# A change to a kernel

A Trainium2 kernel in raw Bass. Each change is traced through the code before it is run; then its result is given, and at the end why.

## The inputs

From the reference program:

~~~python
D_MODEL = 2048
BATCH = 1
SEQ = 256
DEPTH = 1
MEM_LEN = 256
A_HEAD_DIM = 128
A_HEADS = D_MODEL // 256
A_KV_HEADS = A_HEADS // 4
A_GROUP = A_HEADS // A_KV_HEADS
WINDOW = 128
BLOCK = 128
N_BUCKETS = 32
MAX_DISTANCE = 128
B_HEADS = D_MODEL // 512
B_KEY_DIM = 64
B_VAL_DIM = 128
GATE_RANK = 16
GATE_TAU = 16.0
GLA_CHUNK = 16
C_WIDTH = D_MODEL // 4
C_BLOCKS = 4
C_BLOCK_DIM = C_WIDTH // C_BLOCKS
CONV_WIDTH = 4
CONV_LEFT = 2
LRU_C = 8.0
X_HEADS = 4
X_HEAD_DIM = D_MODEL // X_HEADS
D_FF = 4 * D_MODEL
EPS = 1e-6
NEG_INF = -1e30
A_Q = A_HEADS * A_HEAD_DIM
A_KV = A_KV_HEADS * A_HEAD_DIM
B_QK = B_HEADS * B_KEY_DIM
B_V = B_HEADS * B_VAL_DIM
SPLIT_SIZES = (A_Q, A_KV, A_KV, B_QK, B_QK, B_V, B_V, GATE_RANK, GATE_RANK, C_WIDTH, C_WIDTH)
D_IN = sum(SPLIT_SIZES)
D_MIX = A_Q + B_V + C_WIDTH
kernel_name = 'hymba_style_parallel_hybrid_encoder'
~~~

The reference program's inputs, by name, type and shape:

~~~text
x: float32 [1, 256, 2048]
mem: float32 [1, 256, 2048]
rel_bias: float32 [32, 8]
w_in: float32 [1, 2048, 4128]
w_out: float32 [1, 2048, 2048]
attn_sink: float32 [1, 8]
gla_w2_f: float32 [1, 16, 256]
gla_b2_f: float32 [1, 256]
gla_w2_b: float32 [1, 16, 256]
gla_b2_b: float32 [1, 256]
gla_norm: float32 [1, 512]
conv_w: float32 [1, 4, 512]
conv_b: float32 [1, 512]
lru_wa: float32 [1, 2, 4, 128, 128]
lru_ba: float32 [1, 2, 512]
lru_wx: float32 [1, 2, 4, 128, 128]
lru_bx: float32 [1, 2, 512]
lru_lambda: float32 [1, 2, 512]
xq: float32 [1, 2048, 2048]
xk: float32 [1, 2048, 2048]
xv: float32 [1, 2048, 2048]
xo: float32 [1, 2048, 2048]
w_up: float32 [1, 2048, 8192]
w_down: float32 [1, 8192, 2048]
norm_mix_pre: float32 [1, 2048]
norm_mix_post: float32 [1, 2048]
norm_mem: float32 [1, 2048]
norm_x_pre: float32 [1, 2048]
norm_x_post: float32 [1, 2048]
norm_ff_pre: float32 [1, 2048]
norm_ff_post: float32 [1, 2048]
~~~

## The kernel

This version passes the check below. Parts that the changes do not touch are left out, as marked.

~~~python
import math
from contextlib import ExitStack
import numpy as np
import concourse.bass as bass
from concourse import mybir
F32 = mybir.dt.float32
F32R = mybir.dt.float32r
U8 = mybir.dt.uint8
ALU = mybir.AluOpType
ACT = mybir.ActivationFunctionType
AX_X = mybir.AxisListType.X
P = 128
SEQ = 256
MEM = 256
D = 2048
D_IN = 4128
D_FF = 8192
TT = SEQ // P
KC = D // P
NB = 512
# ... lines 21 to 25 left out
B_HEADS, B_KEY, B_VAL, RANK, TAU = 4, 64, 128, 16, 16.0
C_BLKS, TAPS, CONV_LEFT, LRU_C = 4, 4, 2, 8.0
X_HEADS, X_DIM = 4, 512
COL_AQ, COL_AK, COL_BQ, COL_BV, COL_BG, COL_Z, COL_CX, COL_CY = 0, 1024, 1536, 2048, 2560, 3072, 3104, 3616
IN_BLOCKS = [COL_CX, COL_CY, COL_AK, COL_AQ, COL_AQ + NB, COL_BQ, COL_BV, COL_BG]
BLK_K, BLK_V, BLK_OUT, BLK_V_LAST, BLK_Q, BLK_XO, BLK_MLP = 8, 12, 15, 19, 20, 24, 28
QUARTERS = 4
U_OUT, U_Q, U_XO, U_MLP = UPB * BLK_OUT, UPB * BLK_Q, UPB * BLK_XO, UPB * BLK_MLP
UPQ = 8 * UPB
HALF = NB // 2
LEAD, PE_LEAD = UPB + 2, UPB
# ... lines 37 to 43 stand in the diff
REL = 2 * SEQ - 1
LEVELS = 8
def block_chunk(u):
    v = u - UPB * BLK_XO
# ... lines 48 to 56 left out
def block_end(b):
    return UPB * (b + 1) - (2 if isinstance(b, int) and b == BLK_XO else 0)
def constants():
    ident = np.eye(P, dtype=np.float32)
# ... lines 61 to 71 left out
def build_program(nc, t, out):
    ctx = ExitStack()
    with ctx:
        def sb(name, shape, dt=F32):
            return ctx.enter_context(nc.sbuf_tensor(name, shape, dt))
        def sem(name):
            return ctx.enter_context(nc.semaphore(name))
# ... lines 79 to 82 left out
        stage = sb("stage", [P, 2, TT, NB])
        KTr = sb("KTr", [P, KC * MEM])
        Vr = sb("Vr", [P, TT * D])
        M = sb("M", [P, 11264])
        Abuf = sb("Abuf", [P, 2048])
        ident = sb("ident", [P, P])
# ... lines 89 to 95 left out
        def view(tensor, at, *shape):
            n = math.prod(shape)
            v = tensor[:, at:at + n]
            if len(shape) == 1:
                return v
            names = "abc"[:len(shape)]
            return v.rearrange(f"p ({' '.join(names)}) -> p {' '.join(names)}", **dict(zip(names, shape)))
        x_in = view(KTr, 0, TT, D)
        gate_w = view(KTr, 0, 2, 2 * C_BLKS, P)
        bias = view(KTr, 0, A_HEADS, SEQ + P)
        KT = view(KTr, 0, KC, MEM)
        mem_in = view(Vr, 0, TT, D)
        hf = view(Vr, 0, C_BLKS, SEQ)
# ... lines 109 to 120 stand in the diff
        wz_raw = view(M, 9216, KC, 32)
# ... lines 122 to 129 stand in the diff
        rows = Abuf[0:N_ROWS, 0:P]
        qx, PTx, Px = view(Abuf, 0, 4, SEQ), view(Abuf, 1024, TT, SEQ), view(Abuf, 1536, TT, SEQ)
        ssq0, sd0, rs0 = sm[:, 0:4], sm[:, 4:8], sm[:, 8:12]
        ssp = sm[:, 12:20].rearrange("p (t n) -> p t n", t=TT)
        vp, sp_, rp = sm[:, 20:22], sm[:, 22:24], sm[:, 24:26]
        ssn, vn, rn = sm[:, 26:28], sm[:, 28:30], sm[:, 30:32]
        rq, rbq = sm[:, 32:34], sm[:, 34:36]
# ... lines 137 to 139 left out
        def col(name, i):
            return prm[:, ROWS[name][0] + i:ROWS[name][0] + i + 1]
        gp = ctx.enter_context(nc.psum_tensor("gp", [P, 2, TT, NB], F32))
        tp = ctx.enter_context(nc.psum_tensor("tp", [P, 4, NB], F32))
        tpair = tp[:, :, :].rearrange("p (a b) (c n) -> p a (b c) n", a=2, c=2)
        toep = nc.dram_tensor("toep", [P * A_HEADS * REL], F32, kind="Internal").ap()
        raw_landed = [sem(f"raw_landed{i}") for i in range(RING)]
        hi_ready, lo_ready, unit_done = sem("hi_ready"), sem("lo_ready"), sem("unit_done")
        blk_evac = sem("blk_evac")
        sq_read = sem("sq_read")
        x_landed = [sem(f"x_landed{j}") for j in range(UPB)]
        mem_landed = [sem(f"mem_landed{j}") for j in range(4)]
        ident_landed, rows_landed, wz_landed = (sem(n) for n in ("ident_landed", "rows_landed", "wz_landed"))
        row0_landed = sem("row0_landed")
        rel_landed, masks_landed, sink_landed, w2_landed = (sem(n) for n in ("rel_landed", "masks_landed", "sink_landed", "w2_landed"))
        gatew_landed, toep_written, bias_landed = sem("gatew_landed"), sem("toep_written"), sem("bias_landed")
        x_again, gain_landed, out_stored = sem("x_again"), sem("gain_landed"), sem("out_stored")
# ... lines 157 to 162 stand in the diff
        mT, mT_hi, mT_lo = sem("mT"), sem("mT_hi"), sem("mT_lo")
        wz_hi, wz_lo, z_mm, z_ready, zT_mm, zT_ready = (sem(n) for n in ("wz_hi", "wz_lo", "z_mm", "z_ready", "zT_mm", "zT_ready"))
        ssq_done, var_done, sd_done, rs_done = sem("ssq_done"), sem("var_done"), sem("sd_done"), sem("rs_done")
        blk_T, blk_copied = sem("blk_T"), sem("blk_copied")
        blk_half = sem("blk_half")
        lam_u, lam_e, lam_done = sem("lam_u"), sem("lam_e"), sem("lam_done")
        c_conv, c_gate, c_sig, c_tanh, c_a = (sem(n) for n in ("c_conv", "c_gate", "c_sig", "c_tanh", "c_a"))
        c_frac, c_root, c_scan, cy_gelu, oc_ready, oc_hi, oc_lo = (sem(n) for n in ("c_frac", "c_root", "c_scan", "cy_gelu", "oc_ready", "oc_hi", "oc_lo"))
# ... lines 171 to 177 stand in the diff
        q_T, q_copied, q_copied2, x_scores, x_max, x_exp, x_prob, x_T, x_PT, x_pv, x_hi, x_lo = (sem(n) for n in (
            "q_T", "q_copied", "q_copied2", "x_scores", "x_max", "x_exp", "x_prob", "x_T", "x_PT", "x_pv", "x_hi", "x_lo"))
        y_zero, h_sq, h_T, h_hi, h_lo, y_sq, y_out = (sem(n) for n in ("y_zero", "h_sq", "h_T", "h_hi", "h_lo", "y_sq", "y_out"))
        dve_step = sem("dve_step")
        DVE_TILES, POOL_TILES = ((0, 0), (1, 0), (2, 0), (3, 0), (3, 1)), ((0, 1), (1, 1), (2, 1))
# ... lines 183 to 188 stand in the diff
        @block.sync
        def _(sp):
            def load_unit(w, row, column, u):
                sp.dma_start(raw[:, u % RING], w[bass.ds(row, 2 * P), bass.ds(column, NB)]
# ... lines 193 to 208 left out
            for c in range(RING, UPB):
# ... lines 210 to 212 left out
                sp.dma_start(mem_in[:, :, NB * j:NB * (j + 1)], mem_d[:, :, NB * j:NB * (j + 1)]).then_inc(mem_landed[j], 16)
# ... lines 214 to 221 left out
            for u in range(U_XO, U_XO + 2 * UPB):
                b, c = block_chunk(u)
                sp.wait_ge(lo_ready, u - RING + 1)
                load_unit(t["xo"], 2 * P * c, (b - BLK_XO) * NB, u)
            with sp.Fori(2, D // NB) as n:
                load_block(t["xo"], BLK_XO + n, 0, n * NB)
            with sp.Fori(0, QUARTERS) as q:
                for n in range(4):
                    load_block(t["w_up"], BLK_MLP + 8 * q + n, 0, q * D + n * NB)
                for n in range(4):
                    load_block(t["w_down"], BLK_MLP + 8 * q + 4 + n, q * D, n * NB)
            for i, (j, tok) in enumerate(DVE_TILES):
                sp.wait_ge(y_out, i + 1)
                store(sp, j, tok)
# ... lines 236 to 253 stand in the diff
            pool.wait_ge(xT_lo, KC)
            pool.wait_ge(ssq_done, 2)
            for i, name in enumerate(("lru_wa", "lru_wx")):
                pool.dma_start(gate_w[:, i], t[name].rearrange("s g i j -> i (s g) j")).then_inc(gatew_landed, 16)
            pool.wait_ge(c_gate, 4)
            pool.wait_ge(toep_written, 16)
# ... lines 260 to 266 stand in the diff
                    pool.wait_ge(b_mm, 1)
# ... lines 268 to 276 stand in the diff
            pool.dma_start(gain, t["norm_mix_post"].partition_broadcast(P)).then_inc(gain_landed, 16)
            pool.wait_ge(blk_evac, BLK_OUT + 4)
            pool.dma_start(gain, t["norm_x_post"].partition_broadcast(P)).then_inc(gain_landed, 16)
            pool.wait_ge(blk_evac, BLK_XO + 4)
# ... lines 281 to 283 left out
            for i, (j, tok) in enumerate(POOL_TILES):
                pool.wait_ge(y_scaled, i + 1)
                v = Y[:, tok, NB * j:NB * (j + 1)]
                nc.gpsimd.tensor_tensor(v, v, X[:, tok, NB * j:NB * (j + 1)], ALU.add).then_inc(y_sum, 1)
        @block.tensor
        def _(pe):
            def unit(b, u, c, par, Xh, Xl):
                if c == 0 and not (isinstance(b, int) and b < 2):
                    pe.wait_ge(blk_evac, b - 1)
# ... lines 293 to 297 left out
                for kk in range(2):
                    kc = 2 * c + kk
                    for tok in range(TT):
# ... lines 301 to 304 left out
                        mm = pe.matmul(o, xl, whi[:, st, kk, :], start=False, stop=(kc == KC - 1))
                mm.then_inc(unit_done, 1)
            def transpose_block(src, pair, done, chunks=4):
                for i in range(chunks):
                    for tok in range(TT):
                        mm = pe.transpose(tpair[:, pair, i, tok * P:(tok + 1) * P], src[:, tok, i * P:(i + 1) * P], ident[:, :])
                mm.then_inc(done, 1)
            def transpose_half(src, h, tok, done):
                for i in range(2):
                    at = HALF * h + i * P
                    mm = pe.transpose(half_bank(h)[:, i, tok * P:(tok + 1) * P], src[:, tok, at:at + P], ident[:, :])
# ... lines 316 to 333 left out
            def z_product():
# ... lines 335 to 337 left out
                for kc in range(KC):
# ... lines 339 to 341 left out
                    mm = pe.matmul(o, wl, XAh[:, kc, :], start=False, stop=(kc == KC - 1))
                mm.then_inc(z_mm, 1)
            def gates(i, s, kind):
# ... lines 345 to 350 left out
                for g in range(C_BLKS):
                    mm = pe.matmul(tpair[:, 1, g, :], gate_w[:, kind, s * C_BLKS + g, :], xc[:, g, :], start=True, stop=True)
                mm.then_inc(c_gate, 1)
            def attn_scores(i):
# ... lines 355 to 359 left out
                pe.wait_ge(blk_copied, 4 + g)
                for h in range(4):
                    mm = pe.matmul(tpair[:, 1, h, :], qT[:, 4 * g + h, blk * P:(blk + 1) * P], kT[:, g, :], start=True, stop=True)
                mm.then_inc(a_scores, 1)
            def attn_transpose(i):
                pe.wait_ge(a_prob, i + 1)
                for kt in range(2):
                    for h in range(4):
                        mm = pe.transpose(tp[:, 2 + kt, h * P:(h + 1) * P], Sb[:, h, kt * P:(kt + 1) * P], ident[:, :])
                mm.then_inc(a_T, 1)
            def attn_pv(i):
                g = i // 2
                pe.wait_ge(a_PT, i + 1)
                pe.wait_ge(a_PT2, i + 1)
                for kt in range(2):
                    mm = pe.matmul(tp[:, 2, :], av[:, kt, g * P:(g + 1) * P], PTb[:, kt, :], start=(kt == 0), stop=(kt == 1))
                mm.then_inc(a_pv, 1)
# ... lines 377 to 403 stand in the diff
                pe.wait_ge(b_cross, 1)
                pe.wait_ge(blk_evac, 7)
                for it in range(TT):
                    for h in range(B_HEADS):
                        pair, hh = h // 2, h % 2
                        o = tp[:, it, h * B_VAL:(h + 1) * B_VAL]
                        pe.matmul(o, ATd[:, hh, 2 * it + pair, :], bv[:, it, h * B_VAL:(h + 1) * B_VAL], start=True, stop=False)
                        mm = pe.matmul(o, ATx[:, hh, 2 * (1 - it) + pair, :], bv[:, 1 - it, h * B_VAL:(h + 1) * B_VAL],
                                       start=False, stop=True)
                mm.then_inc(b_o, 1)
            def cross_scores(n):
                pe.wait_ge(q_copied, n + 1)
                pe.wait_ge(q_copied2, n + 1)
                if n > 0:
                    pe.wait_ge(x_lo, 2 * n)
                for tok in range(TT):
                    for f in range(4):
                        mm = pe.matmul(tp[:, 2, tok * MEM:(tok + 1) * MEM], qx[:, f, tok * P:(tok + 1) * P], KT[:, 4 * n + f, :],
                                       start=(f == 0), stop=(f == 3))
                mm.then_inc(x_scores, 1)
            def cross_transpose(n):
                pe.wait_ge(x_prob, 2 * (n + 1))
                for mt in range(2):
                    for tok in range(TT):
                        mm = pe.transpose(tp[:, 3, mt * SEQ + tok * P:mt * SEQ + (tok + 1) * P], Px[:, tok, mt * P:(mt + 1) * P], ident[:, :])
                mm.then_inc(x_T, 1)
            def cross_pv(n):
                pe.wait_ge(x_PT, n + 1)
                for f in range(4):
                    for mt in range(2):
                        mm = pe.matmul(tpair[:, 1, f, :], Vt[:, mt, n * X_DIM + f * P:n * X_DIM + (f + 1) * P], PTx[:, mt, :],
                                       start=(mt == 0), stop=(mt == 1))
                mm.then_inc(x_pv, 1)
# ... lines 437 to 442 left out
            for u in range(U_MLP):
# ... lines 444 to 448 left out
                elif u == U_OUT:
# ... lines 450 to 452 left out
                elif b in (BLK_XO, BLK_XO + 1) and c % 2 == 0:
# ... lines 454 to 456 left out
                Xh, Xl = (XBh, XBl) if BLK_K <= b < BLK_OUT or b == BLK_V_LAST or b >= BLK_XO else (XAh, XAl)
                unit(b, u, c, b % 2, Xh, Xl)
                if U_Q - 6 <= u < U_Q + 2:
                    next_half(0, u - (U_Q - 6))
# ... lines 461 to 467 stand in the diff
                if u == 8:
                    pe.wait_ge(rel_landed, 32)
                    pe.matmul(tp[0:A_HEADS, 2, 0:REL], rel_tab[:, :], onehot, start=True, stop=True).then_inc(rel_mm, 1)
                if u in (9, 13, 17, 21):
# ... lines 472 to 477 left out
                    transpose_block(mem_in[:, :, NB * j:NB * (j + 1)], 1, mT)
                if u % 8 == 1 and 1 <= u // 8 <= 6:
                    j = u // 8 - 1
                    pe.wait_ge(blk_evac, j + 1)
                    if j == 0:
                        pe.wait_ge(z_raw, 1)
                    if j == 1:
                        pe.wait_ge(zT_ready, 1)
                    if j == 5:
# ... lines 487 to 504 stand in the diff
                        gates(i, s, kind)
                for i in range(4):
                    if u == 39 + 11 * i:
                        attn_scores(i)
                    if u == 45 + 11 * i:
                        attn_transpose(i)
                    if u == 48 + 11 * i:
                        attn_pv(i)
# ... lines 513 to 523 stand in the diff
                        gla_level(lv)
                if u == 87:
                    gla_out()
                if u == 94:
                    pe.wait_ge(b_norm, 2)
                    transpose_block(obuf, 0, b_T)
                for j, at in enumerate((83, 86, 89, 97)):
                    if u == at:
                        pe.wait_ge(blk_evac, BLK_K + j + 1)
                        if j == 0:
                            pe.wait_ge(a_out, 4)
                        else:
                            pe.wait_ge(blk_copied, 6 + j)
                        transpose_block(stage[:, j % 2], 1, blk_T)
                for n in range(X_HEADS):
                    u0 = U_Q + UPB * n
                    if u == u0 + 9:
                        pe.wait_ge(blk_evac, BLK_Q + n + 1)
# ... lines 542 to 578 left out
        def _(act):
# ... lines 580 to 626 left out
            for u in range(U_MLP):
# ... lines 628 to 635 left out
                if u in (6, 7, 20, 21):
# ... lines 637 to 645 left out
                    src = (x_in if i < 2 else mem_in)[:, i % 2, :]
# ... lines 647 to 664 left out
                for s, (at_r, at_i, at_root) in enumerate(((29, 32, 34), (37, 40, 42))):
                    if u in (at_r, at_i):
# ... lines 667 to 671 left out
                        dst, bname = ((g1, "lru_ba"), (g2, "lru_bx"))[kind]
                        for g in range(C_BLKS):
                            ins = nc.scalar.activation(dst[:, g, :], tpair[:, 1, g, :], ACT.Sigmoid, bias=col(bname, s * C_BLKS + g))
                        ins.then_inc(c_sig, 1)
                    if u == at_r + 1:
                        act.wait_ge(c_sig, 2 * s + 1)
                        act.wait_ge(lam_done, 2)
                        for g in range(C_BLKS):
                            ins = nc.scalar.activation(g3[:, g, :], g1[:, g, :], ACT.Tanh,
                                                       scale=lru_nc[:, s * C_BLKS + g:s * C_BLKS + g + 1])
                        ins.then_inc(c_tanh, 1)
                    if u == at_r + 2:
                        act.wait_ge(c_tanh, s + 1)
                        for g in range(C_BLKS):
                            ins = nc.scalar.activation(g1[:, g, :], g1[:, g, :], ACT.Exp,
                                                       scale=lru_c[:, s * C_BLKS + g:s * C_BLKS + g + 1])
                        ins.then_inc(c_a, 1)
# ... lines 689 to 691 left out
                for i in range(4):
# ... lines 693 to 698 left out
                    if u == 50 + 11 * i:
# ... lines 700 to 702 left out
                        nc.scalar.copy(PTb[:, 0, :], tp[:, 2, :]).then_inc(a_PT, 1)
                    if u == 53 + 11 * i:
                        g, blk = i // 2, i % 2
                        act.wait_ge(a_pv, i + 1)
                        nc.scalar.copy(qT[:, 4 * g:4 * g + 4, blk * P:(blk + 1) * P],
                                       tp[:, 2, :].rearrange("p (h n) -> p h n", h=4)).then_inc(a_out, 1)
                if u == 52:
                    act.wait_ge(la_t, 5)
# ... lines 711 to 717 stand in the diff
                    if u == 56 + 4 * lv:
# ... lines 719 to 731 stand in the diff
                    act.wait_ge(blk_evac, 8)
                    nc.scalar.activation(bg, bg, ACT.Silu).then_inc(b_silu, 1)
                if u == 89:
                    act.wait_ge(b_mm, 1 + LEVELS)
                    nc.scalar.copy(ATx.rearrange("p h a n -> p (h a n)"), tp[:, 0:2, :].rearrange("p h n -> p (h n)")).then_inc(b_cross, 1)
                if u == 92:
                    act.wait_ge(b_o, 1)
                    act.wait_ge(oa_lo, 2)
                    nc.scalar.activation(obuf, tp[:, 0:2, :], ACT.Square).then_inc(b_sq, 1)
# ... lines 741 to 743 left out
                if u == 99:
                    act.wait_ge(b_T, 1)
                    for i in range(4):
                        nc.scalar.activation(XAh[:, 8 + i, :], tpair[:, 0, i, :], ACT.Copy, scale=col("gla_norm", i)).then_inc(ob_hi, 1)
                if u == 70:
                    act.wait_ge(oc_ready, 1)
                    nc.scalar.copy(XAh[:, 12:16, :], hf).then_inc(oc_hi, 1)
                if u in (87, 88):
                    g = u - 87
                    act.wait_ge(a_out, 4)
                    nc.scalar.copy(XAh[:, 4 * g:4 * g + 4, :], qT[:, 4 * g:4 * g + 4, :]).then_inc(oa_hi, 1)
# ... lines 755 to 762 stand in the diff
                        nc.scalar.copy(KT[:, 4 * j:4 * j + 2, :], tpair[:, 1, 0:2, :]).then_inc(blk_half, 1)
                for n in range(4):
                    if u == U_OUT + UPB * n + 11:
                        block_square(BLK_OUT + n, n, 0)
# ... lines 767 to 776 left out
                for n in reversed(range(X_HEADS)):
                    u0 = U_Q + UPB * n
                    if u == u0 + 13:
                        act.wait_ge(q_T, n + 1)
                        nc.scalar.copy(qx[:, 0:2, :], tpair[:, 0, 0:2, :]).then_inc(q_copied, 1)
# ... lines 782 to 845 left out
        def _(dve):
            steps = [0]
            def own(ins):
                steps[0] += 1
                ins.then_inc(dve_step, 1)
                dve.wait_ge(dve_step, steps[0])
# ... lines 852 to 861 left out
            def evac(b, dst, scale, lo_col=0, hi_col=NB, done=True):
                dve.wait_ge(unit_done, block_end(b))
                for tok in range(TT):
                    ins = nc.vector.tensor_scalar(dst[:, tok, :], gp[:, b % 2, tok, lo_col:hi_col], scale[:, tok:tok + 1], None, ALU.mult)
                if done:
                    ins.then_inc(blk_evac, 1)
            def gain_block(b, n, k):
# ... lines 869 to 872 left out
                for tok in (1, 0):
                    if tok == 0:
                        dve.wait_ge(sq_read, 8 * k + 2 * n + 1)
                    ins = nc.vector.tensor_tensor(Y[:, tok, NB * n:NB * (n + 1)], gp[:, b % 2, tok, :], gain[:, NB * n:NB * (n + 1)], ALU.mult)
# ... lines 877 to 916 left out
            for u in range(U_MLP):
# ... lines 918 to 933 left out
                for i, at in enumerate((9, 23)):
                    pair = slice(2 * i, 2 * i + 2)
# ... lines 936 to 946 left out
                if u == 12:
                    dve.wait_ge(z_mm, 1)
                    nc.vector.tensor_copy(zf, tp[0:2 * RANK, 0, 0:SEQ]).then_inc(z_raw, 1)
                if u == 17:
                    dve.wait_ge(z_T, 1)
                    for tok in range(TT):
                        nc.vector.tensor_scalar(zs[:, tok, :], tp[:, tok, 0:32], rs0[:, tok:tok + 1], None, ALU.mult).then_inc(z_ready, 1)
                if u == 12:
                    dve.wait_ge(rel_mm, 1)
                    nc.vector.tensor_copy(relv, tp[0:A_HEADS, 2, 0:REL]).then_inc(rel_ready, 1)
                if u == 13:
# ... lines 958 to 961 left out
                    own(nc.vector.tensor_tensor(s, s, e, ALU.mult))
                    own(nc.vector.tensor_tensor(s2, s, s, ALU.mult))
                    own(nc.vector.tensor_scalar(q4, s2, 1.0 / 17, None, ALU.mult))
                    for odd in (15, 13, 11, 9, 7, 5, 3):
                        own(nc.vector.scalar_tensor_tensor(out=q4, in0=q4, scalar=1.0 / odd, in1=s2, op0=ALU.add, op1=ALU.mult))
                    own(nc.vector.scalar_tensor_tensor(out=s, in0=q4, scalar=1.0, in1=s, op0=ALU.add, op1=ALU.mult))
                    own(nc.vector.tensor_scalar(s2, lam, -1.0, 0.0, ALU.mult, ALU.max))
                    own(nc.vector.scalar_tensor_tensor(out=s, in0=s, scalar=2.0, in1=s2, op0=ALU.mult, op1=ALU.add))
                    nc.vector.tensor_scalar(lru_c, s, -LRU_C, None, ALU.mult).then_inc(lam_done, 1)
                    nc.vector.tensor_scalar(lru_nc, s, LRU_C, None, ALU.mult).then_inc(lam_done, 1)
                if u in (14, 18, 22, 26):
                    j = (u - 14) // 4
# ... lines 974 to 990 stand in the diff
                        dve.wait_ge(blk_half, j + 1)
# ... lines 992 to 999 stand in the diff
                        dve.wait_ge(blk_copied, 1)
                    w = [col("conv_w", tap * C_BLKS + g) for tap in range(TAPS)]
                    own(nc.vector.tensor_scalar(xc[:, g, :], cx[:, g, :], w[CONV_LEFT], col("conv_b", g), ALU.mult, ALU.add))
                    for tap in range(TAPS):
# ... lines 1004 to 1006 left out
                        t0, t1 = max(0, -d), SEQ - max(0, d)
                        ins = nc.vector.scalar_tensor_tensor(out=xc[:, g, t0:t1], in0=cx[:, g, t0 + d:t1 + d], scalar=w[tap],
                                                             in1=xc[:, g, t0:t1], op0=ALU.mult, op1=ALU.add)
                        if g == C_BLKS - 1 and tap == TAPS - 1:
                            ins.then_inc(c_conv, 1)
# ... lines 1012 to 1015 left out
                for s, at in enumerate((31, 39)):
# ... lines 1017 to 1019 left out
                    if u == at + 1:
                        nc.vector.scalar_tensor_tensor(out=g3, in0=g4, scalar=1.0, in1=g3, op0=ALU.add, op1=ALU.mult).then_inc(c_frac, 1)
# ... lines 1022 to 1036 left out
                if u == 46:
                    dve.wait_ge(cy_gelu, 1)
                    nc.vector.tensor_tensor(hf, hf, cy, ALU.mult).then_inc(oc_ready, 1)
                for i in range(4):
                    g, blk = i // 2, i % 2
                    if u == 44 + 11 * i:
# ... lines 1043 to 1046 left out
                        for half in range(2):
                            h0 = 4 * g + 2 * half
                            ins = nc.vector.scalar_tensor_tensor(
# ... lines 1050 to 1052 left out
                        own(nc.vector.reduce_max(mx, Sb, AX_X))
                        own(nc.vector.tensor_tensor(mx, mx, sinkb[:, 4 * g:4 * g + 4], ALU.max))
                        nc.vector.tensor_scalar(nm, mx, -1.0, None, ALU.mult).then_inc(a_max, 1)
                        nc.vector.tensor_tensor(dsk, sinkb[:, 4 * g:4 * g + 4], mx, ALU.subtract).then_inc(a_max, 1)
                    if u == 46 + 11 * i:
                        dve.wait_ge(a_exp, 5 * (i + 1))
                        own(nc.vector.tensor_tensor(den, den, es, ALU.add))
                        own(nc.vector.reciprocal(rden, den))
                        nc.vector.tensor_tensor(Sb, Sb, rden.unsqueeze(2).to_broadcast([P, 4, SEQ]), ALU.mult).then_inc(a_prob, 1)
                    if u == 50 + 11 * i:
                        dve.wait_ge(a_T, i + 1)
# ... lines 1064 to 1105 stand in the diff
                        for hh in range(2):
                            ins = nc.vector.copy_predicated(ATd[:, hh], masks[:, lv:lv + 1, :].to_broadcast([P, 4, P]),
                                                            tp[:, hh, :].rearrange("p (a n) -> p a n", a=4))
                        ins.then_inc(b_AT, 1)
                if u == 93:
                    dve.wait_ge(b_sq, 1)
                    own(nc.vector.reduce_sum(sm_b[:, 0:8], obuf.rearrange("p t (h e) -> p (t h) e", e=B_VAL), AX_X))
                    nc.vector.tensor_scalar(sm_b[:, 0:8], sm_b[:, 0:8], 1.0 / B_VAL, EPS, ALU.mult, ALU.add).then_inc(b_var, 1)
                if u == 95:
                    dve.wait_ge(b_sd, 1)
                    own(nc.vector.reciprocal(sm_b[:, 8:16], sm_b[:, 0:8]))
                    for it in range(TT):
                        ins = nc.vector.tensor_tensor(obuf[:, it].rearrange("p (h e) -> p h e", e=B_VAL),
# ... lines 1119 to 1122 left out
                    for it in range(TT):
                        nc.vector.tensor_tensor(obuf[:, it], obuf[:, it], bg[:, it], ALU.mult).then_inc(b_norm, 1)
                if u == 70:
                    dve.wait_ge(oc_hi, 1)
                    nc.vector.tensor_tensor(XAl[:, 12:16, :], hf, XAh[:, 12:16, :].bitcast(F32), ALU.subtract).then_inc(oc_lo, 1)
# ... lines 1128 to 1287 left out
~~~

## The check

Each version is built for the chip and then run in the instruction-level simulator with its race detector on. The run must end, and the outputs must be finite and agree with the reference within bounds. A version can fail by a data race, a semaphore race, a deadlock, NaN or inf, wrong values, a read of memory that it has not written, or a refusal by the build. The simulator fills memory that was never written with NaN and refuses most reads of bytes that still belong to an earlier tile. The race detector takes semaphore waits and drains, with what follows from them, as order. Queue order serves between TensorE's matmuls and transposes, except in the row-tile case below; on another engine it does not order a compute instruction's write after an earlier compute instruction's read, whatever the distance. It also counts as data races, when nothing orders them, two engines on one PSUM bank and 32-partition quadrant, reads included; two matmuls from different row tiles of one tiling mode into one bank and quadrant; and two Pool instructions in which different Q7 cores both read or both write the same 16 partitions, the cores being counted from each operand's start partition. A wait on an engine's compute instruction covers its earlier compute instructions. Most reads of SBUF or PSUM bytes last written under another tensor's name are refused, padding included.

## Change 1, to the kernel above

~~~diff
--- before.py
+++ after.py
@@ -37,7 +37,7 @@
 ROWS, _at = {}, 0
 for _name, _n in (("norm_mix_pre", 16), ("norm_mem", 16), ("norm_x_pre", 16), ("norm_ff_pre", 16), ("gla_norm", 4),
                   ("conv_w", 16), ("conv_b", 4), ("lru_ba", 8), ("lru_bx", 8), ("lru_lambda", 8),
-                  ("gla_b2_f", 2), ("gla_b2_b", 2)):
+                  ("gla_b2", 4)):
     ROWS[_name] = (_at, _n)
     _at += _n
 N_ROWS = _at
@@ -109,12 +109,13 @@
         ATd, ATx = view(Vr, 1024, 2, 4, P), view(Vr, 2048, 2, 4, P)
         Vt = view(Vr, 0, TT, D)
         cy, xc, g1, g2, g3 = (view(M, 1024 * i, C_BLKS, SEQ) for i in range(5))
-        sums = view(M, 0, 4, 512)
+        sums = view(M, 0, 2, 1024)
         decay = view(M, 2048, 2, 512)
-        qk = view(M, 3072, 4, 512)
+        qk = view(M, 3072, 2, 1024)
         zt, ze = view(M, 3072, 4, SEQ), view(M, 4096, 4, SEQ)
         qT, kT, av = view(M, 5120, A_HEADS, SEQ), view(M, 7168, A_KV, SEQ), view(M, 7680, TT, 256)
-        bqk, bv, bg = view(M, 8192, 4, SEQ), view(M, 9216, TT, NB), view(M, 10240, TT, NB)
+        bq, bk = view(M, 8192, 4, SEQ), view(Vr, 3072, 4, SEQ)
+        bv, bg = view(M, 9216, TT, NB), view(M, 10240, TT, NB)
         masks_raw = view(M, 5120, LEVELS - 1, P)
         obuf = view(M, 5120, TT, NB)
         relv = M[0:A_HEADS, 8192:8192 + REL]
@@ -122,8 +123,8 @@
         zs = view(M, 9728, TT, 32)
         zf = M[0:2 * RANK, 9792:9792 + SEQ]
         onehot = M[0:N_BUCKETS + 1, 10240:10240 + REL]
-        w2 = M[0:RANK, 10752:10752 + 512].rearrange("p (s n) -> p s n", s=2)
-        zT = M[0:RANK, 9216:9216 + 512].rearrange("p (s n) -> p s n", s=2)
+        w2 = M[0:2 * RANK, 10752:10752 + 512].rearrange("p (h n) -> p h n", h=B_HEADS)
+        zT = M[0:2 * RANK, 9216:9216 + SEQ]
         X, Y, gain = view(M, 0, TT, D), view(M, 4096, TT, D), view(M, 8192, D)
         Sb, PTb = view(Abuf, 0, 4, SEQ), view(Abuf, 1024, 2, NB)
         cx = view(Abuf, 1024, C_BLKS, SEQ)
@@ -157,6 +158,7 @@
         tab_set = sem("tab_set")
         tok1_gained = sem("tok1_gained")
         y_added, rp_final, y_scaled, y_sum = (sem(n) for n in ("y_added", "rp_final", "y_scaled", "y_sum"))
+        bk_T, bk_half, bk_copied = (sem(n) for n in ("bk_T", "bk_half", "bk_copied"))
         z_raw, z_T = sem("z_raw"), sem("z_T")
         prm_T, prm_ready, rel_mm, rel_ready = sem("prm_T"), sem("prm_ready"), sem("rel_mm"), sem("rel_ready")
         xT, xT_hi, xT_lo = sem("xT"), sem("xT_hi"), sem("xT_lo")
@@ -171,7 +173,7 @@
         a_scores, a_max, a_exp, a_prob, a_T, a_PT, a_pv, a_out = (sem(n) for n in ("a_scores", "a_max", "a_exp", "a_prob", "a_T", "a_PT", "a_pv", "a_out"))
         a_PT2, oa_hi, oa_lo = sem("a_PT2"), sem("oa_hi"), sem("oa_lo")
         la_mm, la_t, la_ln, la_ready, sums0 = sem("la_mm"), sem("la_t"), sem("la_ln"), sem("la_ready"), sem("sums0")
-        b_decay, b_prod, b_zero, b_mm, b_AT = (sem(n) for n in ("b_decay", "b_prod", "b_zero", "b_mm", "b_AT"))
+        b_decay, b_prod, b_kprod, b_zero, b_mm, b_AT = (sem(n) for n in ("b_decay", "b_prod", "b_kprod", "b_zero", "b_mm", "b_AT"))
         b_sums, b_cross = sem("b_sums"), sem("b_cross")
         b_o, b_sq, b_var, b_sd, b_norm, b_silu, b_T, ob_hi, ob_lo = (sem(n) for n in ("b_o", "b_sq", "b_var", "b_sd", "b_norm", "b_silu", "b_T", "ob_hi", "ob_lo"))
         n_var, n_sd, n_x, n_T, n_hi, n_lo, n_ssq, n_var2, n_sd2 = (sem(n) for n in ("n_var", "n_sd", "n_x", "n_T", "n_hi", "n_lo", "n_ssq", "n_var2", "n_sd2"))
@@ -183,6 +185,9 @@
         out_d = out.rearrange("(t p) d -> p t d", p=P)
         def store(engine, j, tok):
             engine.dma_start(out_d[:, tok, NB * j:NB * (j + 1)], Y[:, tok, NB * j:NB * (j + 1)]).then_inc(out_stored, 16)
+        FWD, BWD = (0, B_KEY), (B_KEY, 2 * B_KEY)
+        def level_half(v, half, s):
+            return v.rearrange("p (m h s) -> p m h s", h=2, s=s)[:, :, half, :]
         def half_bank(h):
             return tpair[:, h // 2 % 2, 2 * (h % 2):2 * (h % 2) + 2, :]
         block = ctx.enter_context(nc.Block())
@@ -236,18 +241,34 @@
             sp.wait_ge(out_stored, (len(DVE_TILES) + len(POOL_TILES)) * 16)
         @block.gpsimd
         def _(pool):
+            def decayed_keys(lv):
+                pool.wait_ge(b_decay, 2 * (lv + 1))
+                pool.wait_ge(bk_copied, 1)
+                keys = bk.rearrange("p h n -> p (h n)")
+                for (r0, r1), half in ((FWD, 0), (BWD, 1)):
+                    s = 1 << lv
+                    nc.gpsimd.tensor_tensor(level_half(qk[r0:r1, 1, :], half, s), level_half(keys[r0:r1], half, s),
+                                            decay[r0:r1, 1 - half, :].rearrange("p (m s) -> p m s", s=s), ALU.mult).then_inc(b_kprod, 1)
             pool.dma_start(rows[0:KC, :], t["norm_mix_pre"].rearrange("(r c) -> r c", c=P)).then_inc(row0_landed, 16)
+            for name, (at, n) in list(ROWS.items())[1:]:
+                if name == "gla_b2":
+                    for s, src in enumerate(("gla_b2_f", "gla_b2_b")):
+                        pool.dma_start(Abuf[at:at + n, B_KEY * s:B_KEY * (s + 1)], t[src].rearrange("(r c) -> r c", c=B_KEY)) \
+                            .then_inc(rows_landed, 16)
+                else:
+                    pool.dma_start(Abuf[at:at + n, 0:P], t[name].rearrange("(r c) -> r c", c=P)).then_inc(rows_landed, 16)
             pool.dma_start(wz_raw, t["w_in"][:, COL_Z:COL_Z + 32].rearrange("(k p) n -> p k n", p=P)).then_inc(wz_landed, 16)
-            for name, (at, n) in list(ROWS.items())[1:]:
-                pool.dma_start(Abuf[at:at + n, 0:P], t[name].rearrange("(r c) -> r c", c=P)).then_inc(rows_landed, 16)
             pool.dma_start(onehot, t["onehot"]).then_inc(rel_landed, 16)
             pool.memset(rel_tab[:, :], -1e30).then_inc(tab_set, 1)
             pool.wait_ge(tab_set, 1)
             pool.dma_start(rel_tab[0:N_BUCKETS, :], t["rel_bias"]).then_inc(rel_landed, 16)
             pool.dma_start(masks_raw, t["masks"]).then_inc(masks_landed, 16)
             pool.dma_start(sinkb[:, :], t["attn_sink"].partition_broadcast(P)).then_inc(sink_landed, 16)
-            pool.dma_start(w2[:, 0, :], t["gla_w2_f"]).then_inc(w2_landed, 16)
-            pool.dma_start(w2[:, 1, :], t["gla_w2_b"]).then_inc(w2_landed, 16)
+            pool.memset(w2, 0.0).then_inc(tab_set, 1)
+            pool.wait_ge(tab_set, 2)
+            for s, name in enumerate(("gla_w2_f", "gla_w2_b")):
+                pool.dma_start(w2[RANK * s:RANK * (s + 1), :, B_KEY * s:B_KEY * (s + 1)],
+                               t[name].rearrange("r (h n) -> r h n", h=B_HEADS)).then_inc(w2_landed, 16)
             pool.wait_ge(rel_ready, 1)
             pool.dma_start(bass.AP(toep.tensor, 0, [[REL, A_HEADS], [A_HEADS * REL, P], [1, REL]]),
                            relv.unsqueeze(1).to_broadcast([A_HEADS, P, REL])).then_inc(toep_written, 16)
@@ -260,7 +281,8 @@
             pool.dma_start(bias, bass.AP(toep.tensor, SEQ - 1 - P, [[A_HEADS * REL - 1, P], [REL, A_HEADS], [1, SEQ + P]])) \
                 .then_inc(bias_landed, 16)
             pool.wait_ge(oc_ready, 1)
-            pool.memset(sums[:, 1:3], 0.0).then_inc(sums0, 1)
+            for arr, (r0, r1) in ((1, FWD), (0, BWD)):
+                pool.memset(sums[r0:r1, arr, :], 0.0).then_inc(sums0, 1)
             for lv in range(LEVELS - 1):
                 s = 1 << lv
                 if lv == 0:
@@ -268,9 +290,11 @@
                     pool.wait_ge(la_ready, 2)
                 else:
                     pool.wait_ge(b_mm, 1 + lv)
-                for arr, half in ((2, 1), (3, 0)):
-                    v = qk[:, arr, :].rearrange("p (m h s) -> p m h s", h=2, s=s)[:, :, half, :]
-                    pool.memset(v, 0.0).then_inc(b_zero, 1)
+                for (r0, r1), half in ((FWD, 1), (BWD, 0)):
+                    pool.memset(level_half(qk[r0:r1, 1, :], half, s), 0.0).then_inc(b_zero, 1)
+                decayed_keys(lv)
+            pool.wait_ge(b_mm, LEVELS)
+            decayed_keys(LEVELS - 1)
             pool.wait_ge(ob_lo, 4)
             pool.wait_ge(oa_lo, 2)
             pool.dma_start(X, t["x"].rearrange("(t p) d -> p t d", p=P)).then_inc(x_again, 16)
@@ -377,27 +401,23 @@
             def gla_level(lv):
                 if lv is None:
                     pe.wait_ge(blk_copied, 6)
+                    pe.wait_ge(bk_copied, 1)
                 else:
                     pe.wait_ge(b_prod, lv + 1)
+                    pe.wait_ge(b_kprod, 2 * (lv + 1))
                     pe.wait_ge(b_AT, lv + 1)
                     if lv < LEVELS - 1:
                         pe.wait_ge(b_zero, 2 * lv + 2)
                 for a in range(2):
-                    for pair in range(2):
-                        at = pair * SEQ
-                        def part(hh, arr, tile):
-                            return qk[B_KEY * hh:B_KEY * (hh + 1), arr, at + tile * P:at + (tile + 1) * P]
-                        for d in range(2 if lv is not None and lv < LEVELS - 1 else 1):
-                            for hh in range(2):
-                                o = tp[:, hh, (2 * a + pair) * P:(2 * a + pair + 1) * P]
-                                rs = slice(B_KEY * hh, B_KEY * (hh + 1))
-                                if lv is None:
-                                    mm = pe.matmul(o, bqk[rs, 2 + pair, a * P:(a + 1) * P], bqk[rs, pair, a * P:(a + 1) * P],
-                                                   start=True, stop=True)
-                                elif lv < LEVELS - 1:
-                                    mm = pe.matmul(o, part(hh, 2 + d, a), part(hh, d, a), start=(d == 0), stop=(d == 1))
-                                else:
-                                    mm = pe.matmul(o, part(hh, 2 + a, a), part(hh, a, 1 - a), start=True, stop=True)
+                    for h in range(B_HEADS):
+                        o = tp[:, h % 2, (2 * a + h // 2) * P:(2 * a + h // 2 + 1) * P]
+                        r, kt, qt = slice(0, P), a, a
+                        if lv is None:
+                            r = slice(*FWD)
+                        elif lv == LEVELS - 1:
+                            r, qt = slice(*(FWD, BWD)[a]), 1 - a
+                        keys, queries = (bk, bq) if lv is None else (v.rearrange("p (h n) -> p h n", h=B_HEADS) for v in (qk[:, 1, :], qk[:, 0, :]))
+                        mm = pe.matmul(o, keys[r, h, kt * P:(kt + 1) * P], queries[r, h, qt * P:(qt + 1) * P], start=True, stop=True)
                 mm.then_inc(b_mm, 1)
             def gla_out():
                 pe.wait_ge(b_AT, LEVELS)
@@ -461,7 +481,7 @@
                 if u < 6:
                     x_half(2 + u)
                 if u == 6:
-                    pe.wait_ge(rows_landed, 16 * (len(ROWS) - 1))
+                    pe.wait_ge(rows_landed, 16 * len(ROWS))
                     pe.transpose(tp[:, 0, 0:N_ROWS], rows, ident[0:N_ROWS, 0:N_ROWS]).then_inc(prm_T, 1)
                 if u == 7:
                     z_product()
@@ -487,18 +507,19 @@
                         pe.wait_ge(la_t, 4)
                     if j > 0:
                         pe.wait_ge(blk_copied, j)
-                    transpose_block(stage[:, j % 2], 0, blk_T, 2 if IN_BLOCKS[j] == COL_AK else 4)
+                    transpose_block(stage[:, j % 2 if j < 5 else 0], 0, blk_T, 2 if IN_BLOCKS[j] == COL_AK else 4)
                 if u == 12:
                     pe.wait_ge(blk_copied, 1)
                     for tok in range(TT):
                         mm = pe.transpose(tp[:, tok, 0:2 * RANK], zf[:, tok * P:(tok + 1) * P], ident[0:2 * RANK, 0:2 * RANK])
                     mm.then_inc(z_T, 1)
+                if u == 51:
+                    pe.wait_ge(blk_copied, 6)
+                    transpose_block(stage[:, 1], 0, bk_T)
                 if u == 14:
                     pe.wait_ge(z_ready, 2)
-                    for s in range(2):
-                        for tok in range(TT):
-                            mm = pe.matmul(tp[0:RANK, 0, s * SEQ + tok * P:s * SEQ + (tok + 1) * P],
-                                           zs[:, tok, s * RANK:(s + 1) * RANK], ident[:, :], start=True, stop=True)
+                    for tok in range(TT):
+                        mm = pe.matmul(tp[0:2 * RANK, 0, tok * P:(tok + 1) * P], zs[:, tok, :], ident[:, :], start=True, stop=True)
                     mm.then_inc(zT_mm, 1)
                 for i, (at, s, kind) in enumerate(((24, 0, 0), (27, 0, 1), (31, 1, 0), (35, 1, 1))):
                     if u == at:
@@ -513,11 +534,10 @@
                 if u == 45:
                     pe.wait_ge(blk_copied, 5)
                     pe.wait_ge(w2_landed, 32)
-                    for s in range(2):
-                        for pair in range(2):
-                            mm = pe.matmul(tpair[:, 0, 2 * s + pair, :], w2[:, s, pair * P:(pair + 1) * P], zT[:, s, :], start=True, stop=True)
+                    for h in range(B_HEADS):
+                        mm = pe.matmul(tpair[:, 0, h, :], w2[:, h, :], zT, start=True, stop=True)
                     mm.then_inc(la_mm, 1)
-                if u == 52:
+                if u == 53:
                     gla_level(None)
                 for lv in range(LEVELS):
                     if u == 56 + 4 * lv:
@@ -711,7 +731,7 @@
                     nc.scalar.activation(ze, ze, ACT.Exp).then_inc(la_ln, 1)
                     act.wait_ge(la_ln, 1)
                     nc.scalar.activation(ze, ze, ACT.Ln, bias=1.0).then_inc(la_ln, 1)
-                if u == 57:
+                if u == 58:
                     act.wait_ge(b_mm, 1)
                     nc.scalar.copy(ATd.rearrange("p h a n -> p (h a n)"), tp[:, 0:2, :].rearrange("p h n -> p (h n)")).then_inc(b_AT, 1)
                 for lv in range(LEVELS):
@@ -719,13 +739,14 @@
                         s = 1 << lv
                         if lv == 0:
                             act.wait_ge(la_ready, 2)
-                            act.wait_ge(sums0, 1)
+                            act.wait_ge(sums0, 2)
                         else:
                             act.wait_ge(b_sums, lv)
                         if lv > 0:
                             act.wait_ge(b_prod, lv)
-                        for half, arr in ((1, 0), (0, 2)):
-                            src = sums[:, arr:arr + 2, :].rearrange("p a (m h s) -> p (a m) h s", h=2, s=s)[:, :, half, :]
+                            act.wait_ge(b_kprod, 2 * lv)
+                        for half, arr in ((1, 0), (0, 1)):
+                            src = level_half(sums[:, arr, :], half, s)
                             dst = decay[:, 1 - half, :].rearrange("p (m s) -> p m s", s=s)
                             nc.scalar.activation(dst, src, ACT.Exp, scale=1.0 / TAU).then_inc(b_decay, 1)
                 if u == 68:
@@ -755,8 +776,11 @@
                 for j in range(6):
                     if u == 8 * j + 14:
                         act.wait_ge(blk_T, j + 1)
-                        dst = (cx, cy, kT, qT[:, 0:4], qT[:, 4:8], bqk)[j]
+                        dst = (cx, cy, kT, qT[:, 0:4], qT[:, 4:8], bq)[j]
                         nc.scalar.copy(dst[:, 0:2, :], tpair[:, 0, 0:2, :]).then_inc(blk_half, 1)
+                if u == 56:
+                    act.wait_ge(bk_T, 1)
+                    nc.scalar.copy(bk[:, 0:2, :], tpair[:, 0, 0:2, :]).then_inc(bk_half, 1)
                 for j, at in enumerate((88, 91, 94, 102)):
                     if u == at:
                         act.wait_ge(blk_T, 7 + j)
@@ -974,17 +998,23 @@
                     chunk_lo(1, XBh, XBl, 4 * j, "norm_mem", mT_hi, 4 * j, mT_lo)
                 if u == 19:
                     dve.wait_ge(zT_mm, 1)
-                    nc.vector.tensor_copy(zT, tp[0:RANK, 0, :].rearrange("p (s n) -> p s n", s=2)).then_inc(zT_ready, 1)
+                    nc.vector.tensor_copy(zT, tp[0:2 * RANK, 0, 0:SEQ]).then_inc(zT_ready, 1)
                 for j in range(8):
                     if u == 8 * j + 11:
                         if 2 <= j < 6:
-                            dve.wait_ge(blk_T, j - 1)
+                            dve.wait_ge(blk_T, j - 1 if j < 5 else 5)
                         if j == 2:
                             evac(j, stage[:, 0, :, 0:256], rs0, 0, 256, done=False)
                             evac(j, av, rs0, 256, 512)
                         elif j == 5:
-                            evac(j, stage[:, 1, :, 0:256], rbq, 0, 256, done=False)
-                            evac(j, stage[:, 1, :, 256:512], rs0, 256, 512)
+                            dve.wait_ge(unit_done, block_end(j))
+                            for arr, scale in ((0, rbq), (1, rs0)):
+                                for tok in range(TT):
+                                    src = gp[:, j % 2, tok, 256 * arr:256 * (arr + 1)].rearrange("p (h n) -> p h n", h=B_HEADS)
+                                    ins = nc.vector.tensor_scalar(stage[:, arr, tok, :].rearrange("p (h d n) -> p h d n", h=B_HEADS, d=2),
+                                                                  src.unsqueeze(2).to_broadcast([P, B_HEADS, 2, B_KEY]),
+                                                                  scale[:, tok:tok + 1], None, ALU.mult)
+                            ins.then_inc(blk_evac, 1)
                         else:
                             evac(j, (stage[:, j % 2] if j < 6 else (bv if j == 6 else bg)), rs0)
                     if j < 6 and u == 8 * j + 14:
@@ -992,8 +1022,11 @@
                         if j == 2:
                             nc.vector.memset(sm[:, 60:61], 0.0).then_inc(blk_copied, 1)
                         else:
-                            dst = (cx, cy, None, qT[:, 0:4], qT[:, 4:8], bqk)[j]
+                            dst = (cx, cy, None, qT[:, 0:4], qT[:, 4:8], bq)[j]
                             nc.vector.tensor_copy(dst[:, 2:4, :], tpair[:, 0, 2:4, :]).then_inc(blk_copied, 1)
+                if u == 56:
+                    dve.wait_ge(bk_half, 1)
+                    nc.vector.tensor_copy(bk[:, 2:4, :], tpair[:, 0, 2:4, :]).then_inc(bk_copied, 1)
                 if u in (15, 16, 17, 20):
                     g = (15, 16, 17, 20).index(u)
                     if g == 0:
@@ -1064,42 +1097,40 @@
                         nc.vector.tensor_copy(PTb[:, 1, :], tp[:, 3, :]).then_inc(a_PT2, 1)
                 if u == 50:
                     dve.wait_ge(la_mm, 1)
-                    for s in range(2):
-                        for pair in range(2):
-                            nc.vector.tensor_scalar(zt[:, 2 * s + pair, :], tpair[:, 0, 2 * s + pair, :],
-                                                    col("gla_b2_f" if s == 0 else "gla_b2_b", pair), None, ALU.add).then_inc(la_t, 1)
+                    for h in range(B_HEADS):
+                        nc.vector.tensor_scalar(zt[:, h, :], tpair[:, 0, h, :], col("gla_b2", h), None, ALU.add).then_inc(la_t, 1)
                 if u == 51:
                     dve.wait_ge(la_t, 4)
                     nc.vector.scalar_tensor_tensor(out=ze, in0=zt, scalar=-1.0, in1=zt, op0=ALU.mult, op1=ALU.min).then_inc(la_t, 1)
                 if u == 53:
                     dve.wait_ge(la_ln, 2)
-                    for s, arr in ((0, 0), (1, 3)):
-                        nc.vector.scalar_tensor_tensor(out=sums[:, arr, :].rearrange("p (a n) -> p a n", a=2), in0=zt[:, 2 * s:2 * s + 2, :],
-                                                       scalar=0.0, in1=ze[:, 2 * s:2 * s + 2, :], op0=ALU.min, op1=ALU.subtract) \
+                    for arr, (r0, r1) in enumerate((FWD, BWD)):
+                        nc.vector.scalar_tensor_tensor(out=sums[r0:r1, arr, :].rearrange("p (a n) -> p a n", a=B_HEADS), in0=zt[r0:r1],
+                                                       scalar=0.0, in1=ze[r0:r1], op0=ALU.min, op1=ALU.subtract) \
                             .then_inc(la_ready, 1)
                 for lv in range(LEVELS):
                     s = 1 << lv
-                    def half_of(v, half, s=s):
-                        return v.rearrange("p (m h s) -> p m h s", h=2, s=s)[:, :, half, :]
                     if u == 57 + 4 * lv:
                         if lv == 0:
                             dve.wait_ge(la_ready, 2)
                         else:
                             dve.wait_ge(b_mm, 1 + lv)
                         dve.wait_ge(b_decay, 2 * (lv + 1))
-                        bq, bk = (bqk[:, a:a + 2, :].rearrange("p a n -> p (a n)") for a in (0, 2))
-                        for arr, src, half, d in ((0, bq, 1, 0), (3, bk, 1, 1), (2, bk, 0, 0), (1, bq, 0, 1)):
-                            dec = decay[:, 1 - half, 256 * d:256 * (d + 1)].rearrange("p (m s) -> p m s", s=s)
-                            ins = nc.vector.tensor_tensor(half_of(qk[:, arr, :], half), half_of(src, half), dec, ALU.mult)
+                        queries = bq.rearrange("p h n -> p (h n)")
+                        for (r0, r1), half in ((FWD, 1), (BWD, 0)):
+                            ins = nc.vector.tensor_tensor(level_half(qk[r0:r1, 0, :], half, s), level_half(queries[r0:r1], half, s),
+                                                          decay[r0:r1, 1 - half, :].rearrange("p (m s) -> p m s", s=s), ALU.mult)
                         ins.then_inc(b_prod, 1)
                         if lv < LEVELS - 1:
-                            up_f, up_b, low_f, low_b = (half_of(sums[:, i, :], h) for i, h in ((0, 1), (1, 1), (2, 0), (3, 0)))
-                            m = 256 // s
-                            own(nc.vector.tensor_tensor(low_f, low_f, up_f[:, :, s - 1:s].to_broadcast([P, m, s]), ALU.add))
-                            own(nc.vector.tensor_tensor(up_b, up_b, low_b[:, :, 0:1].to_broadcast([P, m, s]), ALU.add))
-                            nc.vector.tensor_tensor(up_f, up_f, half_of(sums[:, 0, :], 0)[:, :, s - 1:s].to_broadcast([P, m, s]), ALU.add)
-                            nc.vector.tensor_tensor(low_b, low_b, half_of(sums[:, 3, :], 1)[:, :, 0:1].to_broadcast([P, m, s]), ALU.add) \
-                                .then_inc(b_sums, 1)
+                            (up_f, low_f), (up_b, low_b) = ((sums[r0:r1, arr, :] for arr in range(2)) for r0, r1 in (FWD, BWD))
+                            for i, (dst, half, src, src_half, at) in enumerate(((low_f, 0, up_f, 1, s - 1), (up_b, 1, low_b, 0, 0),
+                                                                                (up_f, 1, up_f, 0, s - 1), (low_b, 0, low_b, 1, 0))):
+                                v = level_half(dst, half, s)
+                                total = level_half(src, src_half, s)[:, :, at:at + 1].to_broadcast([B_KEY, 512 // s, s])
+                                ins = nc.vector.tensor_tensor(v, v, total, ALU.add)
+                                if i < 2:
+                                    own(ins)
+                            ins.then_inc(b_sums, 1)
                             dve.wait_ge(b_sums, lv + 1)
                     if lv < LEVELS - 1 and u == 61 + 4 * lv:
                         dve.wait_ge(b_mm, 2 + lv)
~~~

### Trace

1. Hunks in order.
 - `ROWS`: two bias entries become one of 4 rows.
 - Views: `sums` 2x1024, `qk` 2x1024, `bq` at M 8192, `bk` at Vr 3072..4096, `w2` and `zT` on 32 partitions.
 - Semaphores `bk_T`, `bk_half`, `bk_copied`, `b_kprod`; helpers `FWD`, `BWD`, `level_half`.
 - Pool: `decayed_keys`, bias rows in two DMAs, zeroed `w2`, two partial `sums` memsets, partial `qk` memsets.
 - TensorE: `gla_level` rewritten, `rows_landed` count, `stage` index, `bk_T` transpose at u 51, one zT product per token tile, four la products, first GLA product at u 53.
 - ScalarE: `b_AT` copy at u 58, decay from `sums[:, arr]`, `bk` half copy at 56.
 - VectorE: zT copy, block 5 evacuation with duplication, `bk` copy at 56, bias add, partitioned sums and products.

2. Bias rows. Is the count right? `ROWS` now has 11 names. The first goes to `row0_landed`; nine others give one DMA each and `gla_b2` gives two, so 11 × 16, which matches `16 * len(ROWS)`. Rows at..at+4 receive columns 0:64 from the forward bias and 64:128 from the backward one, so all 128 columns are written before the transpose.

3. `w2`. `pool.memset(w2, 0.0)` raises `tab_set` to 2 and Pool waits for it before the two DMAs into rows 0:16 and 16:32. `w2_landed` reaches 32, which TensorE awaits. The blocks are head h, columns 64s..64s+64, so `w2[:, h, :]` against 32-row `zT` gives forward features on partitions 0:64 and backward ones on 64:128. `onehot` ends at 10751, before 10752. `zT` occupies 9216:9472; `bv` lands there only from block 6, whose evacuation follows the la product through `blk_T` and `la_t`. Clean.

4. Block 5. The evacuation writes `stage[:, 0]` (queries) and `stage[:, 1]` (keys), each head twice, so a 128-column chunk transposes to the same head on both partition halves. Readers of the stages were the block 3 and 4 transposes; the wait is now `blk_T` 5, which covers both. At u 49 the query transpose uses `stage[:, 0]`, by `j % 2 if j < 5 else 0`. At u 51 `blk_copied` 6 frees pair 0 before the key transpose, and `gla_level(None)` at u 53 waits `bk_copied` 1.

5. Does that make a cycle? TensorE at 51 needs VectorE u 54 and ScalarE u 54, which need `blk_T` 6 from TensorE u 49. VectorE u 55 needs the scores of TensorE u 50, issued earlier. TensorE at 53 needs u 56 on both engines; ScalarE there needs `bk_T` from 51, and decay level 0 needs `la_ready` and `sums0` 2. TensorE at 56 needs `b_AT` 1 from ScalarE u 58, which needs `b_mm` 1 from u 53. No cycle in the printed lines; the ring waits are left out.

6. `bk` in Vr 3072..4096. ATx ends at 3072 and `mem_in` covered the place earlier. TensorE's last `mem_in` transpose precedes the one that increments `bk_T`, and a wait covers earlier ones. The V blocks overwrite it only after `unit_done` of units that TensorE issues after `b_kprod` 16 was awaited. ScalarE's own earlier reads of `mem_in` depend on lines left out.

7. Level arithmetic. `sums`: VectorE writes arr 0 on FWD and arr 1 on BWD; Pool zeroes arr 1 FWD and arr 0 BWD, so all four quarters are written. Decay slot 0 comes from arr 0, half 1; slot 1 from arr 1, half 0. Queries: FWD half 1 with slot 0, BWD half 0 with slot 1. Keys: FWD half 0 with slot 1, BWD half 1 with slot 0. These equal the old four products. Key zeros lie on FWD half 1 and BWD half 0. Stale query halves at level 0 hold `zt`, which is written and finite, so a zero key removes them from the products that `masks` selects. Sizes: 1024/2 = 512 columns per slot.

8. Waits on `decay` and `qk`. ScalarE overwrites `decay` after `b_prod` lv and `b_kprod` 2·lv. Pool overwrites keys after `b_mm` 1+lv. VectorE does likewise for the queries from level 1 on. Pool operands of one call all start at partition 0 or all at 64, so core assignment for the same bytes does not change between levels. VectorE input pairs share a start quadrant.

9. TensorE `gla_level`, by operands and banks. The output is `tp[:, h % 2, (2 * a + h // 2) * P: ...]`, thus bank h%2, all four quadrants.
 - lv None: `r = slice(*FWD)`, every product on rows 0:64. One row tile.
 - lv 0 to 6: `r = slice(0, P)`, the whole array. One row tile.
 - lv 7: `r, qt = slice(*(FWD, BWD)[a]), 1 - a`. For a = 0 the four products read partitions 0:64 and write banks 0, 1, 0, 1 at columns 0, 0, 128, 128. For a = 1 they read partitions 64:128 and write banks 0, 1, 0, 1 at columns 256, 256, 384, 384.

10. Are the two kinds at level 7 kept apart? K is 64 in both cases, so they are the same 64-row tiling mode at row tiles 0 and 64. The removed code used `rs = slice(B_KEY * hh, ...)` with bank `hh`, so a row tile always kept its own bank. Now the row tile goes with `a` and the bank with `h % 2`: bank 0 receives row tile 0 (h 0 and 2, a 0) and row tile 64 (h 0 and 2, a 1), in the same quadrants. No `wait_ge` stands inside the loops; the only increment is `mm.then_inc(b_mm, 1)` after the last product.

11. Does queue order or disjoint columns save it? The Trainium skill's PSUM page says two TensorE writes from different row tiles of one tiling mode into one bank and quadrant collide, and that software must synchronise them; disjoint columns do not help, since collision goes by bank and quadrant. The check excludes row tiles from TensorE queue order too. Nothing closes the question: h = 2, a = 0 and h = 0, a = 1 both target bank 0 unordered. bank 1 has the same fault.

12. Remaining places. `ATx` is copied at u 89 after `b_mm` 9, and `gla_out` indexing `ATx[:, hh, 2 * (1 - it) + pair]` still matches 2a + h//2. Numerically the rewrite looks consistent. The first product with BWD rows alone is in level 7, so no earlier row-tile conflict exists in these lines.

13. Weighing: bias counts, `w2`, stage reuse and level arithmetic hold up. The level 7 pair of row tiles in banks 0 and 1 is in program text, on every schedule, with no wait between. The forecast is a reported data race, a PSUM bank conflict between matmuls of row tiles 0 and 64 in `gla_level(7)`.

Verdict before the run: it fails with a data race (chance of passing: 6 in 100).

### Result

The version failed with a data race.

~~~text
PsumBankConflict: PSUM bank conflict (core 0): PE WRITE(tp) and the earlier PE WRITE(tp) both use PSUM bank 4, partitions 0-31, and nothing orders them: the earlier instruction is PE instruction #1357 and engine PE is only synchronized with PE instructions through #1322. PSUM collision: two Tensor Engine matmuls from different row tiles (stationary operands at SBUF partitions 0 and 64, tiling mode 64x128) write the same PSUM bank quadrant (partitions 0-127 and 0-127) without ordering. The PE array runs different row tiles of one tiling mode concurrently; on trn2 this is NRT error 1004 (PSUM_COLLISION) at 4 or more fp32 columns per matmul and silently wrong sums at 1-2 columns.
Prior Instruction I-2832 :  PE Matmult out=[dt.float32@tp_set+128:[[2048, 128], [1, 128]]] in=[dt.float32@M_set+3712:[[11264, 64], [1, 128]], dt.float32@M_set+4608:[[11264, 64], [1, 128]]] start_tensor_calc=True stop_tensor_calc=True tile_size=(64, 128) tile_position=(0, 0) 
Current Instruction I-2834 :  PE Matmult out=[dt.float32@tp_set+256:[[2048, 128], [1, 128]]] in=[dt.float32@M_set+723968:[[11264, 64], [1, 128]], dt.float32@M_set+725120:[[11264, 64], [1, 128]]] start_tensor_calc=True stop_tensor_calc=True tile_size=(64, 128) tile_position=(64, 0) 
~~~

## Trying a fix

Steps 9 to 11 found this fault. The prior matmul, I-2832 at tile_position (0, 0), is h = 2, a = 0; the current I-2834 at (64, 0) is h = 0, a = 1. Both write PSUM bank 4, the first bank of `tp`. Level 7 needs one bank per row tile.

~~~diff
--- before.py
+++ after.py
@@ -417,4 +417,5 @@
                         elif lv == LEVELS - 1:
                             r, qt = slice(*(FWD, BWD)[a]), 1 - a
+                            o = tp[:, a, h * P:(h + 1) * P]
                         keys, queries = (bk, bq) if lv is None else (v.rearrange("p (h n) -> p h n", h=B_HEADS) for v in (qk[:, 1, :], qk[:, 0, :]))
                         mm = pe.matmul(o, keys[r, h, kt * P:(kt + 1) * P], queries[r, h, qt * P:(qt + 1) * P], start=True, stop=True)
@@ -429,5 +430,5 @@
                         o = tp[:, it, h * B_VAL:(h + 1) * B_VAL]
                         pe.matmul(o, ATd[:, hh, 2 * it + pair, :], bv[:, it, h * B_VAL:(h + 1) * B_VAL], start=True, stop=False)
-                        mm = pe.matmul(o, ATx[:, hh, 2 * (1 - it) + pair, :], bv[:, 1 - it, h * B_VAL:(h + 1) * B_VAL],
+                        mm = pe.matmul(o, ATx[:, 1 - it, h, :], bv[:, 1 - it, h * B_VAL:(h + 1) * B_VAL],
                                        start=False, stop=True)
                 mm.then_inc(b_o, 1)
~~~

Row tile 0 now writes only bank 0 of `tp` and row tile 64 only bank 1, four blocks of 128 columns each. `b_AT` 8 still orders level 7 after the earlier readers. The flat copy to `ATx` keeps bank and column, so `ATx[:, 1 - it, h, :]` finds the same product; `ATd` keeps its layout. No semaphore count changes. What remains is a later fault that the stopped run hid, such as reuse of `bk` in `Vr`. Chance of passing: 88 in 100.

The patched version gave wrong values.

~~~text
output 0 (1, 256, 2048): relative error 4.873e-01 (under 2e-2 is asked for); farthest at (0, 227, 281): -5.289143085479736 for 0.4666723310947418
~~~

### A second try, on top of the first

The first cause was right and its race is gone; a wrong value that the stop hid now shows. In the level update, `(up_f, low_f), (up_b, low_b)` is unpacked from a generator of generators. Python first takes both inner generators from the outer one, which leaves `r0, r1` at BWD, and only then runs them. So `up_f` and `low_f` are rows 64:128 too. FWD sums keep their initial values at every level, while BWD arr 0 and arr 1 also get the forward additions. From level 1 on the decays are wrong on both sides. All shapes agree, so nothing is refused. Step 7 checked the initial sums and the products, not this binding. The inner sequence must be built while `r0, r1` hold its own pair; a list does so.

~~~diff
--- before.py
+++ after.py
@@ -1124,5 +1124,5 @@
                         ins.then_inc(b_prod, 1)
                         if lv < LEVELS - 1:
-                            (up_f, low_f), (up_b, low_b) = ((sums[r0:r1, arr, :] for arr in range(2)) for r0, r1 in (FWD, BWD))
+                            (up_f, low_f), (up_b, low_b) = ([sums[r0:r1, arr, :] for arr in range(2)] for r0, r1 in (FWD, BWD))
                             for i, (dst, half, src, src_half, at) in enumerate(((low_f, 0, up_f, 1, s - 1), (up_b, 1, low_b, 0, 0),
                                                                                 (up_f, 1, up_f, 0, s - 1), (low_b, 0, low_b, 1, 0))):
~~~

The four additions become those of the removed code: `low_f` and `up_f` on rows 0:64, `up_b` and `low_b` on rows 64:128, each total read before it is extended. `own` still separates the first two from the last two, whose rows are now disjoint. Inputs of each addition share a start partition. Counts stay. The other generators are consumed with the right names bound. The main risk is a second numeric slip behind this one; the first patch's layout recounts correctly. Chance of passing: 93 in 100.

The patched version passed the check.

The pass confirms both patches together; the patched version was not run on a chip. They cure both faults and give up no part of the change. "From level 1 on the decays are wrong on both sides" is false for BWD: `sums` arr 0 starts at zero there, so level 0's additions leave BWD right, and its decays go wrong from level 2. "Level 7 needs one bank per row tile" overstates: a semaphore wait between the row tiles could serve too.

## Why change 1 failed

The first rule is on the Trainium skill's PSUM page and in the message: different row tiles of one tiling mode must not write one bank and quadrant unordered. The removed code protected itself by using `hh` for both rows and bank. At level 7 the change took the rows from `a` and the bank from `h % 2`. A chip would be harmed: the outputs are 128 fp32 columns, above the 4 at which error 1004 is measured.

The second rule is Python's: the body of a nested generator looks up the outer loop's variables when it runs, not when it is made. The removed code took its four views from a single generator with plain array and half indices, and so had no outer loop variable to lose.

The trace in hindsight. Steps 9 to 11 named the colliding pair, h = 2, a = 0 against h = 0, a = 1, and the run bore them out.

Step 12, "Numerically the rewrite looks consistent", is false, and step 13's "level arithmetic hold up" with it. Step 7 compared the products and the initial sums, but not the additions that extend the sums between levels. Once the race was gone, the first try's run showed the wrong values; the list in the patched version removes them.

Step 5's ring waits and step 6's earlier ScalarE reads rest on left-out lines; the passing run reports no fault there.

To carry over. When matmuls are regrouped so that a loop index newly selects the stationary operand's start partition, check that the PSUM bank follows the same index, or that a wait or an explicit drain orders the row tiles of one tiling mode that share a bank and quadrant. When views are unpacked from nested generators, check which loop values the inner ones see when they run.
